# A change to a kernel

A Trainium2 kernel in raw Bass. Each change is traced through the code before it is run; then its result is given, and at the end why.

## The inputs

From the reference program:

~~~python
D_MODEL = 1024
BATCH = 1
SEQ = 256
DEPTH = 2
DEC_BATCH = 8
DEC_SEQ = 4
PAST_LEN = 1024
PAGE_SIZE = 128
N_AB = (DEPTH + 1) // 2
N_C = DEPTH // 2
MLA_HEADS = 8
Q_LORA = 384
KV_LORA = 256
NOPE_DIM = 64
ROPE_DIM = 32
QK_DIM = NOPE_DIM + ROPE_DIM
V_DIM = 64
ROPE_THETA = 10000.0
Q_BLOCK = 128
GLA_HEADS = 4
GLA_DK = 128
GLA_DV = 128
GLA_GATE_RANK = 16
GLA_TAU = 16.0
GLA_CHUNK = 64
S5_GROUP = 16
S5_GROUPS = D_MODEL // S5_GROUP
S5_STATE = 64
DT_MIN = 0.001
DT_MAX = 0.1
D_FF = 4 * D_MODEL
PLE_DIM = 256
EPS = 1e-6
IN_SPLITS = (Q_LORA, KV_LORA, ROPE_DIM, GLA_HEADS * GLA_DK, GLA_HEADS * GLA_DK,
             GLA_HEADS * GLA_DV, GLA_GATE_RANK, GLA_HEADS * GLA_DV)
IN_AB = sum(IN_SPLITS)
MIX_AB = MLA_HEADS * V_DIM + GLA_HEADS * GLA_DV
kernel_name = 'mla_gla_s5_hybrid_step'
~~~

The reference program's inputs, by name, type and shape:

~~~text
x_prompt: float32 [1, 256, 1024]
x_sample: float32 [8, 4, 1024]
cache_ckv: float32 [1, 80, 128, 256]
cache_kpe: float32 [1, 80, 128, 32]
state_gla: float32 [1, 8, 4, 128, 128]
state_s5_re: float32 [1, 8, 64, 64]
state_s5_im: float32 [1, 8, 64, 64]
page_table: int32 [8, 8]
p_prompt: float32 [2, 1, 256, 256]
p_sample: float32 [2, 8, 4, 256]
g_norm_ab: float32 [1, 1024]
w_in_ab: float32 [1, 1024, 2736]
g_qlat: float32 [1, 384]
w_uq: float32 [1, 384, 768]
g_kvlat: float32 [1, 256]
w_ukv: float32 [1, 256, 1024]
g_qh: float32 [1, 96]
g_kh: float32 [1, 96]
w_gla_a2: float32 [1, 16, 512]
b_gla_a: float32 [1, 512]
g_gla_o: float32 [1, 128]
w_out_ab: float32 [1, 1024, 1024]
g_norm_c: float32 [1, 1024]
s5_a_re: float32 [1, 64, 64]
s5_a_im: float32 [1, 64, 64]
s5_log_dt: float32 [1, 64]
s5_b_re: float32 [1, 64, 64, 16]
s5_b_im: float32 [1, 64, 64, 16]
s5_c_re: float32 [1, 64, 16, 64]
s5_c_im: float32 [1, 64, 16, 64]
s5_d: float32 [1, 1024]
w_glu: float32 [1, 1024, 2048]
g_norm_mlp: float32 [2, 1024]
w_up: float32 [2, 1024, 4096]
w_down: float32 [2, 4096, 1024]
g_norm_ple: float32 [2, 1024]
w_ple_gate: float32 [2, 1024, 1024]
w_ple_proj: float32 [2, 256, 1024]
~~~

## The kernel

This version passes the check below. Parts that the changes do not touch are left out, as marked.

~~~python
from contextlib import ExitStack
import numpy as np
import concourse.bass as bass
from concourse import mybir
F32 = mybir.dt.float32
I32 = mybir.dt.int32
ALU = mybir.AluOpType
ACT = mybir.ActivationFunctionType
AX = mybir.AxisListType
P = 128
D, DB = 1024, 8
TP, NS, TS = 256, 8, 4
# ... lines 13 to 16 left out
QB, KB = 3, 2
# ... lines 18 to 24 left out
SB = 32
J = TP // TS + NS
JP = TP // TS
# ... lines 28 to 32 left out
UNITS = (["cq01", "cq2kv0", "kv1x"] + ["gq0", "gq1", "gk0", "gk1", "gv0", "gv1", "gr0", "gr1"]
# ... lines 34 to 37 left out
U = {n: i for i, n in enumerate(UNITS)}
def lay(sizes):
    at, out = 0, {}
# ... lines 41 to 44 left out
CONST, NCONST = lay([("ident", 128), ("tri", 128), ("tri4", 32), ("causal", 384), ("newmask", 32),
                     ("perm", 128), ("cosN", T), ("sinN", T), ("cosC", 256), ("sinC", 256), ("page4", 4),
                     ("seqmask", 8)])
PARAM, NPARAM = lay([("g_ab", 8), ("g_mlp0", 8), ("g_ple0", 8), ("g_c", 8), ("g_mlp1", 8), ("g_ple1", 8),
# ... lines 49 to 57 left out
class Groups:
    def __init__(self):
        self.of = {}
        self.order = {"main": 0, "side": 0}
        self.freed = [0] * 8
    def add(self, name, kind, readers=1):
        n = self.order[kind]
        bank = n % 4 + (4 if kind == "side" else 0)
        self.of[name] = (kind, bank, n + 1, self.freed[bank], readers)
        self.order[kind] += 1
        self.freed[bank] += readers
def plan():
    g = Groups()
    side = lambda name, r=1: g.add(name, "side", r)
    main = lambda name, r=1: g.add(name, "main", r)
# ... lines 73 to 85 left out
        for tt in range(3):
# ... lines 87 to 102 left out
    for tt in range(2):
# ... lines 104 to 121 left out
    for tt in range(3):
# ... lines 123 to 146 left out
    main("ol0", 2)
    pairs(26, NP)
    side("mT1")
    side("mB1", 2)
    side("l1")
    main("ol1", 2)
    side("oa")
    for i in range(8):
        main(("out", i))
# ... lines 156 to 165 stand in the diff
        side(("ss", 1 + 3 * L))
        for i in range(FB):
            main(("up", L, i), 2)
        if L == 0:
            for i in range(8):
                side(("G", i), 4)
            for i in range(16):
                side(("BT", i))
        for i in range(8):
            main(("down", L, i))
        side(("ss", 2 + 3 * L))
        for i in range(8):
            main(("proj", L, i))
            main(("gate", L, i), 1)
    return g
def program(nc, ins, outs):
    g = plan()
    ctx = ExitStack()
    with ctx:
        sb = lambda name, n, dt=F32: ctx.enter_context(nc.sbuf_tensor(name, [P, n], dt))
        sem = lambda name: ctx.enter_context(nc.semaphore(name))
        ring = [sb(f"ring{i}", UNIT) for i in range(RING)]
        hT = sb("hT", DB * T)
        nT = sb("nT", DB * T)
        sq = sb("sq", 4 * T)
        rs = sb("rs", T)
        const = sb("const", NCONST)
        par = sb("par", NPARAM)
# ... lines 194 to 199 stand in the diff
        tmp = sb("tmp", 600)
        PS = [ctx.enter_context(nc.psum_tensor(f"ps{i}", [P, 512], F32)) for i in range(8)]
        def view(buf, offset, size, **shape):
            v = buf[:, offset:offset + size]
            if shape:
                keys = list(shape)
                v = v.rearrange("p (" + " ".join(keys) + ") -> p " + " ".join(keys), **{k: shape[k] for k in keys})
            return v
        ab = lambda name, **s: view(arena, *AB[name], **s)
        s5 = lambda name, **s: view(arena, *S5A[name], **s)
        cst = lambda name, **s: view(const, *CONST[name], **s)
        prm = lambda name, **s: view(par, *PARAM[name], **s)
        bc = lambda ap, shape: ap.broadcast_to(shape)
        h3 = view(hT, 0, DB * T, b=DB, t=T)
        n3 = view(nT, 0, DB * T, b=DB, t=T)
# ... lines 215 to 230 left out
        S = ab("S", k=NPG, b=NS, c=32)
# ... lines 232 to 253 left out
        at = kto
# ... lines 255 to 283 left out
        mix = n3
        Bre, Bim = s5("Bre", s=SB, i=4, c=32), s5("Bim", s=SB, i=4, c=32)
        Cre, Cim = s5("Cre", s=SB, i=5, c=32), s5("Cim", s=SB, i=5, c=32)
        toep = s5("toep", s=SB, i=4, c=32)
        a2 = s5("a2", f=FB, t=T)
        to0, a20, b0 = S5A["toep"][0], S5A["a2"][0], S5A["Bre"][0]
        braw = [view(arena, to0 + 512 * i, 512, s=SB, c=16) for i in range(2)]
# ... lines 291 to 308 stand in the diff
         unstack_in, out_done) = sems("const_in params_in x_in w_in lin_in p_in0 p_in1 kpe_in table_in wukT_in s5raw_in x0_in "
                                      "stack_in unstack_in out_done")
        main_ready, side_ready, sumsq_step, atto_half, cpage_used = sems("main_ready side_ready sumsq_step atto_half cpage_used")
        dve_step, act_step = sems("dve_step act_step")
        (ones_set, ga_one, qbd_zero, s5_zero, toep_zero, sq_ready, n_ready, cqn_ready, ckvn_ready, kpeg_ready, kpe_squared, kper_ready, qh_ready, kh_ready,
# ... lines 314 to 325 stand in the diff
        page_in = [sem(f"page_in{i}") for i in range(4)]
        table2_in = sem("table2_in")
        cpage_in = [sem(f"cpage_in{i}") for i in range(SLOTS)]
        evacuated = [sem(f"evacuated{i}") for i in range(8)]
        block = ctx.enter_context(nc.Block())
        def result(eng, name):
            kind, bank, n = g.of[name][:3]
            eng.wait_ge(main_ready if kind == "main" else side_ready, n)
            return PS[bank]
        def bank_of(name):
            return evacuated[g.of[name][1]]
        def copied(eng, name, n=None):
            _, bank, _, before, readers = g.of[name]
            eng.wait_ge(evacuated[bank], before + (readers if n is None else n))
        def unit_done(u):
            n = UNITS[u]
            last = {"cq01": "cq1", "cq2kv0": "ckv0", "kv1x": "ga"}.get(n)
            if last is None:
# ... lines 344 to 351 left out
                elif n[:4] == "down":
                    last = ("down", int(n[4]), int(n[6:]) // 2)
                elif n[:4] == "proj":
                    last = ("proj", int(n[4]), 7)
                elif n[:4] == "gate":
                    last = ("gate", int(n[4]), 2 * int(n[6:]) + 1)
# ... lines 358 to 363 stand in the diff
            sp.dma_start(par[:, :], ins["param"]).then_inc(params_in, 16)
            sp.dma_start(hT[:, :], ins["x"]).then_inc(x_in, 16)
            sp.dma_start(table2[0:1, :], ins["table"]).then_inc(table2_in, 16)
            def weights(lo, hi):
                for u in range(lo, hi):
                    if u >= RING:
                        sp.wait_ge(main_ready, unit_done(u - RING))
                    sp.dma_start(ring[u % RING][:, :], ins["stream"][u]).then_inc(unit_in[u % RING], 16)
            def page(n):
                return sp.value_load(table2[0:1, n:n + 1], min_val=0, max_val=POOL - 1)
            def page_pairs(lo, hi):
                for p in range(lo, hi):
                    if p >= 4:
                        sp.wait_ge(side_ready, g.of[("sc", p - 4)][2])
                    for j in range(2):
                        sp.dma_start(pages[:, p % 4, j].rearrange("p k n -> p (k n)"),
                                     ins["ckvT"][bass.ds(page(2 * p + j), 1)].rearrange("o p n -> (o p) n")).then_inc(page_in[p % 4], 16)
            def value_pages(lo, hi):
                for n in range(lo, hi):
                    m = n - SLOTS
                    if m >= 0:
                        sp.wait_ge(cpage_used, m + 1 if m < 31 else m)
                    if m >= 31:
                        sp.wait_ge(main_ready, g.of["ol0"][2])
                    sp.dma_start(cpages[:, n % SLOTS], ins["ckv"][bass.ds(page(n), 1)].rearrange("o p n -> (o p) n")).then_inc(cpage_in[n % SLOTS], 16)
            first = U["up0_0"] + 1
            weights(0, first)
            sp.wait_ge(table2_in, 16)
            sp.wait_ge(main_ready, g.of["kpss"][2])
            page_pairs(0, 22)
            sp.wait_ge(gmix_ready, GH)
            copied(sp, ("su", GH - 1, 1))
            value_pages(0, SLOTS)
            page_pairs(22, 30)
# ... lines 398 to 404 stand in the diff
                pool.memset(ones[:, i * P:(i + 1) * P], v).then_inc(ones_set, 1)
            pool.memset(eps[:, :], EPS).then_inc(ones_set, 1)
            pool.memset(ga[0:32, :], 1.0).then_inc(ga_one, 1)
            pool.memset(ab("qbd"), 0.0).then_inc(qbd_zero, 1)
            pool.memset(ab("qpe"), 0.0).then_inc(qbd_zero, 1)
            pool.dma_start(table[0:1, :], ins["table"]).then_inc(table_in, 16)
# ... lines 411 to 413 left out
            for i in range(NG):
                for j in range(4):
                    pg = page(i // 2, 4 * (i % 2) + j)
                    pool.dma_start(kpe[32 * j:32 * j + 32, i, :], ins["kpeT"][bass.ds(pg, 1)].rearrange("o p k -> (o p) k")).then_inc(kpe_in, 16)
            pool.dma_start(arena[:, 0:AB["cqn"][0]], ins["wu"]).then_inc(w_in, 16)
            pool.dma_start(arena[:, So + 1024:So + 2048], ins["wukT"]).then_inc(wukT_in, 16)
            pool.dma_start(lin[0:17, :], ins["lin"]).then_inc(lin_in, 16)
            pool.dma_start(pT[:, :], ins["p"][0]).then_inc(p_in0, 16)
            pool.wait_ge(ckvn_ready, 1)
            pool.dma_start(outs["ckv"], ab("ckvn")).then_inc(out_done, 16)
            copied(pool, "kpe")
            pool.dma_start(outs["kpe"], kpen[64:96, :]).then_inc(out_done, 16)
            pool.wait_ge(main_ready, g.of[("att", H - 1)][2])
            for h in range(GH + 1):
                if h >= 2:
                    copied(pool, ("su", h - 2, 0))
                    copied(pool, ("su", h - 2, 1))
                    pool.dma_start(outs["gla_s"][h - 2], s0[h % 2].rearrange("p b v -> p (b v)")).then_inc(s0_out[h % 2], 16)
                if h < GH:
                    if h >= 2:
                        pool.wait_ge(s0_out[h % 2], 16 * (h // 2))
                    pool.dma_start(s0[h % 2].rearrange("p b v -> p (b v)"), ins["s0"][h]).then_inc(s0_in[h % 2], 16)
            for h in range(GH):
                copied(pool, ("gs", h, 1))
            for h in range(GH):
                pool.dma_start(outs["gla_p"][h], st[:, h, 3]).then_inc(out_done, 16)
            copied(pool, ("su", GH - 1, 0))
            copied(pool, ("su", GH - 1, 1))
            pool.dma_start(outs["gla_s"][GH - 1], s0[(GH - 1) % 2].rearrange("p b v -> p (b v)")).then_inc(s0_out[(GH - 1) % 2], 16)
            copied(pool, "oa")
            pool.wait_ge(out_done, 16 * (2 + GH))
            for i in range(2):
                pool.wait_ge(s0_out[i], 16 * GH // 2)
            for i, n in enumerate(("b_re", "b_im")):
                pool.dma_start(arena[:, to0 + 512 * i:to0 + 512 * i + 512], ins[n]).then_inc(s5raw_in, 16)
            for i, n in enumerate(("c_re", "c_im")):
                pool.dma_start(arena[:, to0 + 1024 + 512 * i:to0 + 1536 + 512 * i], ins[n]).then_inc(s5raw_in, 16)
# ... lines 451 to 474 stand in the diff
        @block.tensor
        def _(pe):
            def bank(name):
                _, b, _, before, _ = g.of[name]
                if before:
                    pe.wait_ge(evacuated[b], before)
                return PS[b]
            def ready(ins, name):
                ins.then_inc(main_ready if g.of[name][0] == "main" else side_ready, 1)
            def unit(name):
                u = U[name]
                pe.wait_ge(unit_in[u % RING], 16 * (u // RING + 1))
                return ring[u % RING]
            def sumsq(k):
                ps = bank(("ss", k))
                for b in range(DB):
                    pe.wait_ge(sq_ready, 8 * k + b + 1)
# ... lines 492 to 496 left out
            def project(name, w, col, m, width, rhs, wait=None, base=0, off=0, blocks=DB, last=True, first=True):
# ... lines 498 to 506 left out
            def norm_wait(k):
                return lambda b: pe.wait_ge(n_ready, 8 * k + b + 1)
# ... lines 509 to 586 left out
            ident = cst("ident")
# ... lines 588 to 594 left out
            for h in range(H):
                mm = pe.matmul(ps[0:TN, h * TN:h * TN + TN], kh[0:QK, h, TP:T], qh[0:QK, h, TP:T], start=h == 0, stop=h == H - 1,
                               skip_group_check=True)
# ... lines 598 to 625 left out
            for q in range(4):
                for k in range(KB):
                    at = (q * KB + k) * 64
# ... lines 629 to 696 left out
            for h in range(GH):
# ... lines 698 to 709 left out
                for c in range(1, NCH):
                    mm = pe.matmul(ps[:, GC * c:GC * c + GC], st[:, h, c - 1], qb[:, h, GC * c:GC * c + GC], start=False, stop=c == NCH - 1,
                                   skip_group_check=True)
# ... lines 713 to 731 left out
            def weighted_values(c):
# ... lines 733 to 741 left out
                for n in range(32 * c, 32 * c + 32):
                    pe.wait_ge(cpage_in[n % SLOTS], 16 * (n // SLOTS + 1))
                    b, kk = n // NPG, n % NPG
                    for k in range(KB):
                        at = P * k + 32 * (b - 4 * c)
# ... lines 747 to 793 left out
            def s5_matrices():
                pe.wait_ge(b_copied, 16)
                pe.wait_ge(c_copied, 20)
                for i in range(8):
                    ps = bank(("G", i))
                    for s in range(4):
                        for n, (bm, cm) in enumerate(((Bre, Cre), (Bim, Cim))):
                            blk = 4 * i + s
# ... lines 802 to 810 left out
            def ple(L):
# ... lines 812 to 814 left out
                for i in range(8):
                    project(("proj", L, i), wp, P * i, P, D, lambda k: p3[:, k], blocks=2)
                    if i % 2 == 0:
                        w = unit(f"gate{L}_{i // 2}")
                    project(("gate", L, i), w, P * (i % 2), P, 256, nk, norm_wait(2 + 3 * L) if i == 0 else None)
            mlp(0)
            ple(0)
            sumsq(3)
# ... lines 823 to 829 stand in the diff
                        blk = 2 * i + s
# ... lines 831 to 849 stand in the diff
                project(("glu_a", i), w, 0, P, 256, nk)
                project(("glu_g", i), w, P, P, 256, nk)
            mlp(1)
            ple(1)
        @block.scalar
        def _(act):
            step = [0]
            def link(ins):
                step[0] += 1
                ins.then_inc(act_step, 1)
                act.wait_ge(act_step, step[0])
            def squares(k):
                for b in range(DB):
# ... lines 863 to 870 left out
                    act.activation(sq3[:, b % 4], h3[:, b], ACT.Square).then_inc(sq_ready, 1)
# ... lines 872 to 885 left out
            act.activation(kpen[64:96, :], ps[64:96, 0:T], ACT.Copy).then_inc(bank_of("kpe"), 1)
            ps = result(act, "ga")
            act.wait_ge(ga_one, 1)
            act.activation(ga[0:16, :], ps[0:16, 0:T], ACT.Copy).then_inc(bank_of("ga"), 1)
            copied(act, "kpe")
            act.activation(sq96k[64:96], bc(kpen[64:96, :].unsqueeze(1), [32, H, T]), ACT.Square).then_inc(kpe_squared, 1)
            rsqrt(tA, "cqss", scale=1.0 / (QB * P))
            rsqrt(tB, "ckvss", scale=1.0 / (KB * P))
            for i in range(GH):
                ps = result(act, ("gq", i))
                act.activation(gq[:, i], ps[:, 0:T], ACT.Copy, scale=float(GD) ** -0.5).then_inc(bank_of(("gq", i)), 1)
# ... lines 897 to 912 left out
            for tt in range(2):
                ps = result(act, ("v", tt))
                act.activation(vtok[:, tt], ps[:, :], ACT.Copy).then_inc(bank_of(("v", tt)), 1)
            ps = result(act, "ctok")
            act.activation(ab("ctok")[0:TN, :], ps[0:TN, 0:256], ACT.Copy).then_inc(bank_of("ctok"), 1)
# ... lines 918 to 928 left out
            for h in range(H):
# ... lines 930 to 936 left out
                if h >= 2:
                    if h % 2 == 0:
                        act.wait_ge(atto_half, h // 2)
                    else:
                        act.wait_ge(main_ready, g.of[("atto", (h - 2) // 2)][2])
                act.activation(pTt[:, h % 2], ps[:, 0:384], ACT.Copy).then_inc(bank_of(("attT", h)), 1)
# ... lines 943 to 959 left out
            for h in range(GH):
                ps = result(act, ("ktok", h))
                act.activation(ktok[:, h, 0:TP], ps[:, 0:TP], ACT.Copy).then_inc(bank_of(("ktok", h)), 1)
                act.activation(ktok[0:TN, h, TP:384], ps[0:TN, TP:384], ACT.Copy).then_inc(bank_of(("ktok", h)), 1)
# ... lines 964 to 977 left out
            def weights(c):
                copied(act, f"mB{c}")
                act.activation(S[:, :, 4 * c:4 * c + 4], S[:, :, 4 * c:4 * c + 4], ACT.Exp, scale=SCALE).then_inc(p_all, 1)
                new = ab("snew")[0:TN, P * c:P * c + P]
                act.activation(new, new, ACT.Exp, scale=SCALE).then_inc(p_all, 1)
# ... lines 983 to 1003 left out
            act.wait_ge(out_done, 16 * (2 + GH))
            act.activation(cf(0), prm("log_dt"), ACT.Exp).then_inc(s5_exp, 1)
# ... lines 1006 to 1008 left out
            act.activation(cf(4), cf(1), ACT.Exp).then_inc(s5_sin, 1)
            act.activation(cf(5), cf(2), ACT.Sin).then_inc(s5_sin, 1)
            act.activation(cf(6), cf(2), ACT.Sin, scale=0.5).then_inc(s5_sin, 1)
            table_with_exp_and_ln()
            act.wait_ge(s5_zero, 1)
            for e in range(4):
# ... lines 1015 to 1018 left out
                for r, dst in enumerate((Bre, Bim)):
                    for half in range(2):
                        lo = 64 * half
                        act.activation(dst[lo:lo + 64, :, 3 - e, 16 * half:16 * half + 16], src[r][lo:lo + 64], ACT.Copy).then_inc(b_copied, 1)
# ... lines 1023 to 1035 left out
            for i in range(8):
                ps = result(act, ("G", i))
                copied(act, ("G", i), 2)
                for k in (2, 3):
                    act.activation(toep[32 * k:32 * k + 32, 4 * i:4 * i + 4, k:4], ps[0:32, :].rearrange("p (s i c) -> p s i c", s=4, i=4)[:, :, 0:4 - k],
                                   ACT.Copy).then_inc(bank_of(("G", i)), 1)
            for i in range(0, 16, 2):
                ps = result(act, ("BT", i))
                act.activation(Bre[:, 2 * i:2 * i + 4].rearrange("p s i c -> p (s i c)"), ps[:, :], ACT.Copy).then_inc(bank_of(("BT", i)), 1)
            squares(2)
            rsqrt(rs[:, :], ("ss", 2))
# ... lines 1047 to 1060 stand in the diff
            rsqrt(rs[:, :], ("ss", 4))
            for i in range(FB):
                relu(1, i)
            squares(5)
            rsqrt(rs[:, :], ("ss", 5))
            gates(16, [("gate", 1, i) for i in range(8)])
        @block.vector
        def _(dve):
            step = [0]
            V = nc.vector
            def link(ins):
                step[0] += 1
                ins.then_inc(dve_step, 1)
                dve.wait_ge(dve_step, step[0])
            def norm(k, gain):
                copied(dve, ("ss", k))
                for b in range(DB):
# ... lines 1078 to 1081 left out
                    V.scalar_tensor_tensor(o, x, gain[:, b:b + 1], r, ALU.mult, ALU.mult).then_inc(n_ready, 1)
# ... lines 1083 to 1085 left out
            for i in range(3):
                ps = result(dve, f"cq{i}")
                copied(dve, f"cq{i}", 1)
                V.tensor_scalar(cqn[:, i], ps[:, 0:T], prm("g_qlat")[:, i:i + 1], None, ALU.mult).then_inc(bank_of(f"cq{i}"), 1)
            for i in range(2):
                ps = result(dve, f"ckv{i}")
                copied(dve, f"ckv{i}", 1)
                V.tensor_scalar(ckvn[:, i], ps[:, 0:T], prm("g_kvlat")[:, i:i + 1], None, ALU.mult).then_inc(bank_of(f"ckv{i}"), 1)
            for name, n, x, done in (("cqss", QB, cqn, cqn_ready), ("ckvss", KB, ckvn, ckvn_ready)):
                copied(dve, name)
                V.tensor_tensor(x, x, bc((tA if n == QB else tB).unsqueeze(1), [P, n, T]), ALU.mult).then_inc(done, 1)
# ... lines 1097 to 1107 left out
            V.tensor_scalar(ab("kpe"), ab("kpe"), prm("g_kpe"), None, ALU.mult).then_inc(ckpe_scaled, 1)
            dve.wait_ge(ckpe_scaled, 1)
            kpc = ab("kpe", c=4, b=2, n=256)
            for c in range(4):
# ... lines 1112 to 1114 left out
                V.tensor_tensor(krt[:, c % 2], ps[:, :].rearrange("p (b n) -> p b n", b=2), bc(cst("sinC").unsqueeze(1), [P, 2, 256]), ALU.mult).then_inc(bank_of(("krotc", c)), 1)
                link(V.tensor_tensor(kpc[:, c], kpc[:, c], bc(cst("cosC").unsqueeze(1), [P, 2, 256]), ALU.mult))
                copied(dve, ("krotc", c))
                V.tensor_tensor(kpc[:, c], kpc[:, c], krt[:, c % 2], ALU.add).then_inc(ckpe_ready, 1)
# ... lines 1119 to 1124 left out
            for h in range(H):
                ps = result(dve, ("q", h))
                copied(dve, ("q", h), 1)
                V.tensor_scalar(qh[0:QK, h], ps[0:QK, 0:T], prm("g_qh")[0:QK], None, ALU.mult).then_inc(bank_of(("q", h)), 1)
            copied(dve, "kpe")
            V.tensor_scalar(kh[64:96, 0], kpen[64:96, :], prm("g_kh")[64:96], None, ALU.mult).then_inc(kpeg_ready, 1)
            for h in range(H):
                ps = result(dve, ("k", h))
                copied(dve, ("k", h), 1)
                V.tensor_scalar(kh[0:NOPE, h], ps[0:NOPE, 0:T], prm("g_kh")[0:NOPE], None, ALU.mult).then_inc(bank_of(("k", h)), 1)
# ... lines 1135 to 1154 left out
            V.tensor_tensor(kh[64:96], r96[64:96], bc(tB[64:96].unsqueeze(1), [32, H, T]), ALU.mult).then_inc(kh_ready, 1)
# ... lines 1156 to 1168 left out
            for h in range(H):
                V.tensor_tensor(snew[0:TN, :, h], ps[0:TN, TN * h:TN * h + TN].rearrange("p (b t) -> p b t", t=TS), nm, ALU.add).then_inc(bank_of("snew"), 1)
            def key_sums(lo, hi):
                for p in range(lo, hi):
                    b, k = p // 4, 2 * (p % 4)
                    for j in range(2):
                        copied(dve, ("ke", p, j))
                        V.tensor_reduce(ssq[:, (k + j) * NS + b], ksq[:, j], AX.X, ALU.add).then_inc(ksum_ready, 1)
# ... lines 1177 to 1231 left out
            for h in range(GH):
                for c in range(NCH):
                    name = ("gs", h, c % 2)
                    ps = result(dve, name)
                    add = ps[:, P * (c // 2):P * (c // 2) + P]
# ... lines 1237 to 1242 left out
            for h in range(GH):
# ... lines 1244 to 1249 left out
                V.tensor_scalar(ogt[:, h], ps[:, 0:T], prm("g_o"), None, ALU.mult).then_inc(bank_of(("go", h)), 1)
# ... lines 1251 to 1256 left out
                for c in range(2):
                    ps = result(dve, ("su", h, c))
                    V.tensor_tensor(s0[h % 2][:, 4 * c:4 * c + 4], s0[h % 2][:, 4 * c:4 * c + 4], ps[:, :].rearrange("p (b v) -> p b v", v=GD),
                                    ALU.add).then_inc(bank_of(("su", h, c)), 1)
            def four(x, c):
                return x[:, :, 4 * c:4 * c + 4]
            def key_squares(c):
# ... lines 1264 to 1266 left out
                ss = ssq.rearrange("p (k b) h -> p k b h", b=NS)
                kp = kpss.rearrange("p (k b) -> p k b", b=NS)
                V.tensor_tensor(four(ss, c), four(ss, c), bc(four(kp, c).unsqueeze(3), [P, NPG, 4, H]), ALU.add).then_inc(ssq_ready, 1)
# ... lines 1270 to 1279 left out
            def maxima(c):
                ps = result(dve, f"mT{c}")
                V.tensor_reduce(stat[:, c:c + 1], ps[:, 0:P], AX.X, ALU.max).then_inc(bank_of(f"mT{c}"), 1)
                copied(dve, f"mT{c}")
                V.tensor_scalar(diag[:, P * c:P * c + P], cst("ident"), stat[:, c:c + 1], None, ALU.mult).then_inc(diag_ready, 1)
            def less_maxima(c):
                ps = result(dve, f"mB{c}")
                Sc = four(S, c).rearrange("p k b c -> p k (b c)")
                V.tensor_tensor(Sc, Sc, bc(ps[:, 0:P].unsqueeze(1), [P, NPG, P]), ALU.subtract).then_inc(bank_of(f"mB{c}"), 1)
                new = ab("snew")[0:TN, P * c:P * c + P]
                V.tensor_tensor(new, new, ps[0:TN, 0:P], ALU.subtract).then_inc(bank_of(f"mB{c}"), 1)
# ... lines 1291 to 1317 left out
            def add_to_h(names):
                for i, n in enumerate(names):
                    ps = result(dve, n)
                    V.tensor_tensor(h3[:, i], h3[:, i], ps[:, 0:T], ALU.add).then_inc(bank_of(n), 1)
# ... lines 1322 to 1326 left out
            def gated(base, values, gates, permuted=False):
                for i in range(8):
# ... lines 1329 to 1338 left out
                    V.tensor_tensor(h, h, x, ALU.add).then_inc(h_gated, 1)
            add_to_h([("out", i) for i in range(8)])
            norm(1, prm("g_mlp0"))
            def s5_prepare():
# ... lines 1343 to 1347 left out
                t0, t1 = tA[:, 0:32], tA[:, 32:64]
# ... lines 1349 to 1356 left out
                V.tensor_scalar(cf(2), cf(2), 3.1415925, -3.1415925, ALU.min, ALU.max).then_inc(s5_angle, 1)
                up(0, range(0, 2))
                dve.wait_ge(s5_sin, 3)
                tt(cf(6), cf(6), cf(6), ALU.mult)
                link(V.tensor_scalar(cf(6), cf(6), -2.0, 1.0, ALU.mult, ALU.add))
                lr, li, l2r, l2i, l4r, l4i = (cf(i) for i in range(7, 13))
                tt(lr, cf(4), cf(6), ALU.mult)
                tt(li, cf(4), cf(5), ALU.mult)
                for (pr, pi), (xr, xi) in (((l2r, l2i), (lr, li)), ((l4r, l4i), (l2r, l2i))):
                    tt(t0, xr, xr, ALU.mult)
                    tt(t1, xi, xi, ALU.mult)
                    tt(pr, t0, t1, ALU.subtract)
                    tt(t0, xr, xi, ALU.mult)
# ... lines 1370 to 1375 stand in the diff
                link(V.reciprocal(cf(13), cf(13)))
                link(V.tensor_scalar(cf(14), lr, -1.0, None, ALU.add))
                tt(t0, cf(14), are, ALU.mult)
                tt(t1, li, aim, ALU.mult)
                tt(cf(15), t0, t1, ALU.add)
                tt(cf(15), cf(15), cf(13), ALU.mult)
                tt(t0, li, are, ALU.mult)
                tt(t1, cf(14), aim, ALU.mult)
                tt(t0, t0, t1, ALU.subtract)
                tt(cf(14), t0, cf(13), ALU.mult)
                def cmul(out, x, cr, ci, done):
                    cr, ci = (bc(c.unsqueeze(2), [P, SB, 16]) for c in (cr, ci))
# ... lines 1388 to 1392 left out
                    V.tensor_tensor(out[1], t16[0], t16[1], ALU.add).then_inc(done, 1)
# ... lines 1394 to 1402 left out
                V.tensor_copy(t0[:, 0:1], cf(0)[:, 0:1]).then_inc(c_power, 1)
# ... lines 1404 to 1410 left out
                    up(0, range(10 + 2 * e, 12 + 2 * e))
            s5_prepare()
            up(0, range(20, FB))
            dve.wait_ge(toep_zero, 1)
            for i in range(8):
                ps = result(dve, ("G", i))
# ... lines 1417 to 1422 stand in the diff
            add_to_h([("down", 0, i) for i in range(8)])
# ... lines 1424 to 1454 stand in the diff
            up(1, range(FB))
            add_to_h([("down", 1, i) for i in range(8)])
            norm(5, prm("g_ple1"))
            gated(16, [("proj", 1, i) for i in range(8)], [("gate", 1, i) for i in range(8)])
def constants():
    c = np.zeros((P, NCONST), np.float32)
    def put(name, rows, a):
        at, n = CONST[name]
        c[rows, at:at + n] = a
    p = np.arange(P)
    put("ident", slice(None), np.eye(P))
    put("tri", slice(None), (p[:, None] <= p[None, :]) & (p[:, None] // GC == p[None, :] // GC))
# ... lines 1467 to 1492 left out
def arrays(a):
# ... lines 1494 to 1503 left out
    at = np.cumsum([0, 384, 256, 32, 512, 512, 512, 16, 512])
# ... lines 1505 to 1538 left out
    put("s5_d", np.tile(a["s5_d"][0].reshape(SB, 32).T, (4, 1)))
# ... lines 1540 to 1546 left out
    states = lambda w: w.reshape(SB, P, 16).transpose(1, 0, 2).reshape(P, -1)
    r = {
        "const": constants(), "param": par, "x": blocks(x.T), "stream": np.stack(stream),
        "table": a["page_table"].reshape(1, -1),
        "wu": np.concatenate(wu, 1),
        "p": np.stack([blocks(np.concatenate([a["p_prompt"][i][0], a["p_sample"][i].reshape(TN, -1)], 0).T) for i in range(2)]),
        "kpeT": a["cache_kpe"][0].transpose(0, 2, 1),
        "ckvT": a["cache_ckv"][0].reshape(pool, PAGE, KB, P).transpose(0, 3, 2, 1).reshape(pool, P, KB * PAGE),
        "ckv": a["cache_ckv"][0],
        "lin": np.concatenate([a["w_gla_a2"][0], a["b_gla_a"]], 0),
        "wukT": ukv[:, :, :NOPE].reshape(256, 4, P).transpose(2, 1, 0).reshape(P, -1),
# ... lines 1558 to 1564 stand in the diff
        "s5_p": (P, 64), "s5_s": (P, 512)}
def kernel(**inputs):
    import concourse.bacc as bacc
    from concourse.bass_utils import run_bass_kernel_spmd
    nc = bacc.Bacc("TRN2", target_bir_lowering=False, num_devices=1)
    data = arrays(inputs)
    ins = {k: nc.dram_tensor(f"in_{k}", v.shape, mybir.dt.from_np(v.dtype), kind="ExternalInput").ap() for k, v in data.items()}
    outs = {k: nc.dram_tensor(f"out_{k}", s, F32, kind="ExternalOutput").ap() for k, s in OUTS.items()}
    program(nc, ins, outs)
    got = run_bass_kernel_spmd(nc, [{f"in_{k}": v for k, v in data.items()}], core_ids=[0]).results[0]
    got = {k: np.asarray(got[f"out_{k}"]) for k in OUTS}
    def tokens(m, b):
# ... lines 1577 to 1585 left out
~~~

## The check

Each version is built for the chip and then run in the instruction-level simulator with its race detector on. The run must end, and the outputs must be finite and agree with the reference within bounds. A version can fail by a data race, a semaphore race, a deadlock, NaN or inf, wrong values, a read of memory that it has not written, or a refusal by the build. The simulator fills memory that was never written with NaN and refuses most reads of bytes that still belong to an earlier tile. The race detector takes semaphore waits and drains, with what follows from them, as order. Queue order serves between TensorE's matmuls and transposes, except in the row-tile case below; on another engine it does not order a compute instruction's write after an earlier compute instruction's read, whatever the distance. It also counts as data races, when nothing orders them, two engines on one PSUM bank and 32-partition quadrant, reads included; two matmuls from different row tiles of one tiling mode into one bank and quadrant; and two Pool instructions in which different Q7 cores both read or both write the same 16 partitions, the cores being counted from each operand's start partition. A wait on an engine's compute instruction covers its earlier compute instructions. Most reads of SBUF or PSUM bytes last written under another tensor's name are refused, padding included.

## Change 1, to the kernel above

~~~diff
--- before.py
+++ after.py
@@ -156,10 +156,12 @@
     for L in range(2):
         if L == 1:
             side(("ss", 3))
-            for i in range(16):
-                main(("v5", i))
-            for i in range(8):
-                main(("y5", i))
+            for i in range(-3, 8):
+                for j in range(2):
+                    if i + 3 < 8:
+                        main(("v5", 2 * i + 6 + j), 4)
+                if i >= 0:
+                    main(("y5", i))
             for i in range(8):
                 main(("glu_a", i))
                 main(("glu_g", i))
@@ -194,6 +196,7 @@
         ones = sb("ones", 4 * P)
         pT = sb("pT", 2 * T)
         eps = sb("eps", 1)
+        act_mark = sb("act_mark", 1)
         table = sb("table", NS * NPG, I32)
         table2 = sb("table2", NS * NPG, I32)
         arena = sb("arena", NARENA)
@@ -291,18 +294,23 @@
         craw = [view(arena, to0 + 1024 + 512 * i, 512, s=SB, c=16) for i in range(2)]
         cur = [view(arena, to0 + 2048 + 512 * i, 512, s=SB, c=16) for i in range(2)]
         t16 = [view(arena, to0 + 3072 + 512 * i, 512, s=SB, c=16) for i in range(2)]
-        vb = view(arena, a20, J * 64, j=J, r=2, s=SB)
-        ustk = view(arena, a20 + J * 64, SB * J, s=SB, j=J)
-        X = view(arena, b0, 2 * SB * J, r=2, s=SB, j=J)
+        ustk = view(arena, a20, SB * J, s=SB, j=J)
+        to = a20 + SB * J
+        rcos, rsin, mag = (view(arena, to + SB * JP * i, SB * JP, s=SB, j=JP) for i in range(3))
+        rt = [view(arena, to + SB * JP * 2 + 1024 * i, 1024) for i in range(2)]
+        vs0 = to + 3 * SB * JP
+        vs = view(arena, vs0, 512, r=2, s=SB, b=NS)
+        fin0 = vs0 + 512
+        fin = view(arena, fin0, 64, r=2, s=SB)
+        X = view(arena, b0, 2 * SB * 128, r=2, s=SB, j=128)
+        x0v = view(pT, 0, 512, r=2, s=SB, b=NS)
+        zq = [view(nT, 512 * i, 512, r=2, s=4, j=JP) for i in range(2)]
+        zs = [view(nT, 1024 + 512 * i, 512, r=2, s=4, j=JP) for i in range(2)]
+        zt = view(tmp, 0, 512, r=2, s=4, j=JP)
+        pq = [view(sq, 512 * i, 512, r=2, s=4, j=JP) for i in range(2)]
+        xt = view(sq, 0, 1024, o=2, r=2, s=SB, b=NS)
         coef = s5("coef")
         cf = lambda i: coef[:, 32 * i:32 * (i + 1)]
-        xs0 = a20 + J * 64 + SB * J
-        fin0 = xs0 + 512 + 1024
-        prod = view(arena, fin0 + 64, 128, o=2, r=2, s=SB)
-        fin = view(arena, fin0, 64, r=2, s=SB)
-        part = view(arena, fin0 + 192, 64, r=2, s=SB)
-        xs = view(arena, a20 + J * 64 + SB * J, 512, r=2, s=SB, b=NS)
-        xt = view(arena, a20 + J * 64 + SB * J + 512, 1024, o=2, r=2, s=SB, b=NS)
         def sems(names):
             return [sem(n) for n in names.split()]
         (const_in, params_in, x_in, w_in, lin_in, p_in0, p_in1, kpe_in, table_in, wukT_in, s5raw_in, x0_in, stack_in,
@@ -314,12 +322,12 @@
          qbd_ready, qpe_ready, negmax_ready, p_exp, p_ready, softplus_ready, lg_ready, diff_ready, decay_ready, gla_ready,
          vmask_ready, gmix_ready, ckpe_squared, ckpe_scaled, ckpe_ready, m_ready, diag_ready, p_all, states_ready, ksum_ready, ssq_ready, kfactor_ready,
          gate_exp, h_gated, s5_exp, s5_sin, s5_lambda, s5_angle, b_power, c_power, b_copied, c_copied, pow_done, x_start, scan_ready,
-         y_ready, gelu_ready, final_ready, cpow_used) = sems(
+         gelu_ready, pool_step, rotation_ready, turned_back, toep_d, x_ready) = sems(
             "ones_set ga_one qbd_zero s5_zero toep_zero sq_ready n_ready cqn_ready ckvn_ready kpeg_ready kpe_squared kper_ready qh_ready kh_ready "
             "qbd_ready qpe_ready negmax_ready p_exp p_ready softplus_ready lg_ready diff_ready decay_ready gla_ready "
             "vmask_ready gmix_ready ckpe_squared ckpe_scaled ckpe_ready m_ready diag_ready p_all states_ready ksum_ready ssq_ready kfactor_ready "
             "gate_exp h_gated s5_exp s5_sin s5_lambda s5_angle b_power c_power b_copied c_copied pow_done x_start scan_ready "
-            "y_ready gelu_ready final_ready cpow_used")
+            "gelu_ready pool_step rotation_ready turned_back toep_d x_ready")
         unit_in = [sem(f"unit_in{i}") for i in range(RING)]
         s0_in = [sem(f"s0_in{i}") for i in range(2)]
         s0_out = [sem(f"s0_out{i}") for i in range(2)]
@@ -358,6 +366,16 @@
                 else:
                     last = ("glu_g", int(n[3:]))
             return g.of[last][2]
+        def stack(eng, tokens):
+            for i in tokens:
+                for q in range(4):
+                    eng.dma_start(ustk[32 * i:32 * i + 32].rearrange("p (b q) j -> p b q j", q=4)[:, :, q],
+                                  n3[32 * q:32 * q + 32, :, i * J:(i + 1) * J]).then_inc(stack_in, 16)
+        def unstack(eng, tokens):
+            for i in tokens:
+                for q in range(4):
+                    eng.dma_start(n3[32 * q:32 * q + 32, :, i * J:(i + 1) * J],
+                                  ustk[32 * i:32 * i + 32].rearrange("p (b q) j -> p b q j", q=4)[:, :, q]).then_inc(unstack_in, 16)
         @block.sync
         def _(sp):
             sp.dma_start(const[:, :], ins["const"]).then_inc(const_in, 16)
@@ -398,7 +416,12 @@
             value_pages(SLOTS, 32)
             page_pairs(30, NP)
             value_pages(32, NS * NPG)
-            weights(first, len(UNITS))
+            weights(first, U["glu4"] + 1)
+            sp.wait_ge(n_ready, 32)
+            stack(sp, range(2))
+            sp.wait_ge(gelu_ready, 8)
+            unstack(sp, range(2))
+            weights(U["glu4"] + 1, len(UNITS))
         @block.gpsimd
         def _(pool):
             for i, v in enumerate((1.0 / 1024, 1.0 / 96, 1.0 / 128, 1.0)):
@@ -451,24 +474,62 @@
             pool.memset(arena[:, b0:to0], 0.0).then_inc(s5_zero, 1)
             pool.wait_ge(c_copied, 20)
             pool.memset(arena[:, to0:to0 + SB * 128], 0.0).then_inc(toep_zero, 1)
+            for i in range(8):
+                pool.wait_ge(main_ready, g.of[("down", 0, i)][2])
+            pool.wait_ge(s5_lambda, 1)
+            step = [0]
+            def link(ins):
+                step[0] += 1
+                ins.then_inc(pool_step, 1)
+                pool.wait_ge(pool_step, step[0])
+            tt = lambda o, x, y, op: link(pool.tensor_tensor(o, x, y, op))
+            small = [rt[i][:, 0:32] for i in range(2)]
+            def squared(out, x):
+                tt(small[0], x[0], x[0], ALU.mult)
+                tt(small[1], x[1], x[1], ALU.mult)
+                tt(out[0], small[0], small[1], ALU.subtract)
+                tt(small[0], x[0], x[1], ALU.mult)
+                tt(out[1], small[0], small[0], ALU.add)
+            power = [(cf(0), cf(1)), (cf(2), cf(3))]
+            squared(power[0], (cf(6), cf(5)))
+            squared(power[1], power[0])
+            for _ in range(2):
+                tt(cf(4), cf(4), cf(4), ALU.mult)
+            link(pool.memset(rcos[:, :, 0:1], 1.0))
+            link(pool.memset(rsin[:, :, 0:1], 0.0))
+            n, at = 1, 1
+            while n < JP:
+                pr, pi = (bc(x.unsqueeze(2), [P, SB, n]) for x in power[at])
+                a, b = (rt[i][:, 0:SB * n].rearrange("p (s n) -> p s n", n=n) for i in range(2))
+                for out, cr, ci, op in ((rcos, pr, pi, ALU.subtract), (rsin, pi, pr, ALU.add)):
+                    tt(a, rcos[:, :, 0:n], cr, ALU.mult)
+                    tt(b, rsin[:, :, 0:n], ci, ALU.mult)
+                    tt(out[:, :, n:2 * n], a, b, op)
+                n *= 2
+                if n < JP:
+                    squared(power[1 - at], power[at])
+                at = 1 - at
+            link(pool.tensor_copy(mag, bc(cf(4).unsqueeze(2), [P, SB, JP])))
+            pool.memset(mag[:, :, 0:1], 0.0).then_inc(rotation_ready, 1)
             pool.wait_ge(main_ready, g.of[("proj", 0, 7)][2])
+            pool.dma_start(pT[:, 0:512], ins["x0"]).then_inc(x0_in, 16)
+            for i in range(8):
+                blk = slice(4 * i, 4 * i + 4)
+                pool.wait_ge(scan_ready, i + 1)
+                if i == 0:
+                    pool.wait_ge(sq_ready, 32)
+                    copied(pool, ("ss", 3))
+                z = zs[i % 2]
+                pool.tensor_tensor(pq[0], z, bc(rcos[:, blk].unsqueeze(1), [P, 2, 4, JP]), ALU.mult)
+                pool.memset(X[:, :, blk, 0:1], 0.0)
+                link(pool.tensor_tensor(pq[1], z, bc(rsin[:, blk].unsqueeze(1), [P, 2, 4, JP]), ALU.mult))
+                pool.tensor_tensor(X[:, 0, blk, 1:JP + 1], pq[0][:, 0], pq[1][:, 1], ALU.subtract)
+                link(pool.tensor_tensor(X[:, 1, blk, 1:JP + 1], pq[0][:, 1], pq[1][:, 0], ALU.add))
+                pool.tensor_copy(fin[:, :, blk], X[:, :, blk, JP]).then_inc(turned_back, 1)
+            pool.wait_ge(states_ready, 1)
+            pool.dma_start(outs["s5_p"], arena[:, fin0:fin0 + 64]).then_inc(out_done, 16)
+            pool.dma_start(outs["s5_s"], arena[:, vs0:vs0 + 512]).then_inc(out_done, 16)
             pool.dma_start(pT[:, :], ins["p"][1]).then_inc(p_in1, 16)
-            pool.wait_ge(n_ready, 32)
-            for i in range(4):
-                for q in range(4):
-                    pool.dma_start(ustk[32 * i:32 * i + 32].rearrange("p (b q) j -> p b q j", q=4)[:, :, q],
-                                   n3[32 * q:32 * q + 32, :, i * J:(i + 1) * J]).then_inc(stack_in, 16)
-            pool.wait_ge(main_ready, g.of[("v5", 15)][2])
-            for r in range(2):
-                pool.dma_start(X[:, r, :, JP:J], ins["x0"][r].rearrange("p (s b) -> p s b", b=NS)).then_inc(x0_in, 16)
-            pool.wait_ge(gelu_ready, 8)
-            for i in range(4):
-                for q in range(4):
-                    pool.dma_start(n3[32 * q:32 * q + 32, :, i * J:(i + 1) * J],
-                                   ustk[32 * i:32 * i + 32].rearrange("p (b q) j -> p b q j", q=4)[:, :, q]).then_inc(unstack_in, 16)
-            pool.wait_ge(states_ready, 2)
-            pool.dma_start(outs["s5_p"], arena[:, fin0:fin0 + 64]).then_inc(out_done, 16)
-            pool.dma_start(outs["s5_s"], arena[:, xs0:xs0 + 512]).then_inc(out_done, 16)
             pool.wait_ge(h_gated, 24)
             pool.dma_start(outs["y"], hT[:, :]).then_inc(out_done, 16)
             pool.wait_ge(out_done, 16 * (2 + GH + 2 + 1))
@@ -823,7 +884,10 @@
             pe.wait_ge(stack_in, 256)
             for i in range(16):
                 copied(pe, ("BT", i))
-            for i in range(16):
+            for i in range(8):
+                copied(pe, ("G", i))
+            pe.wait_ge(toep_d, 1)
+            def inputs(i):
                 ps = bank(("v5", i))
                 for s in range(2):
                     for r, bm in enumerate((Bre, Bim)):
@@ -831,19 +895,24 @@
                         mm = pe.matmul(ps[:, (2 * s + r) * J:(2 * s + r) * J + J], bm[:, blk].rearrange("p i c -> p (i c)"), ustk[:, blk],
                                        start=s == 0 and r == 0, stop=s == 1 and r == 1, skip_group_check=True)
                 ready(mm, ("v5", i))
-            pe.wait_ge(scan_ready, 1)
-            pe.wait_ge(x0_in, 32)
-            for i in range(8):
-                copied(pe, ("G", i))
-            for i in range(8):
+            def outputs(i):
                 ps = bank(("y5", i))
+                for s in range(4):
+                    pe.matmul(ps[:, s * J:s * J + J], toep[:, 4 * i + s].rearrange("p i c -> p (i c)"), ustk[:, 4 * i + s],
+                              start=s == 0, stop=False, skip_group_check=True)
+                pe.wait_ge(x_ready, i + 1)
                 for s in range(4):
                     blk = 4 * i + s
                     o = ps[:, s * J:s * J + J]
-                    pe.matmul(o, Cre[:, blk, 1:5].rearrange("p i c -> p (i c)"), X[:, 0, blk], start=s == 0, stop=False, skip_group_check=True)
-                    pe.matmul(o, Cim[:, blk, 1:5].rearrange("p i c -> p (i c)"), X[:, 1, blk], start=False, stop=False, skip_group_check=True)
-                    mm = pe.matmul(o, toep[:, blk].rearrange("p i c -> p (i c)"), ustk[:, blk], start=False, stop=s == 3, skip_group_check=True)
+                    pe.matmul(o, Cre[:, blk, 1:5].rearrange("p i c -> p (i c)"), X[:, 0, blk, 0:J], start=False, stop=False, skip_group_check=True)
+                    mm = pe.matmul(o, Cim[:, blk, 1:5].rearrange("p i c -> p (i c)"), X[:, 1, blk, 0:J], start=False, stop=s == 3, skip_group_check=True)
                 ready(mm, ("y5", i))
+            for i in range(-3, 8):
+                if i + 3 < 8:
+                    inputs(2 * i + 6)
+                    inputs(2 * i + 7)
+                if i >= 0:
+                    outputs(i)
             pe.wait_ge(unstack_in, 256)
             for i in range(8):
                 w = unit(f"glu{i}")
@@ -1047,14 +1116,26 @@
             gates(0, [("gate", 0, i) for i in range(8)])
             squares(3)
             rsqrt(rs[:, :], ("ss", 3))
-            act.wait_ge(stack_in, 256)
-            for i in range(0, 16, 2):
+            act.wait_ge(n_ready, 32)
+            stack(act, range(2, 4))
+            act.wait_ge(x0_in, 16)
+            def sample_inputs(i):
                 ps = result(act, ("v5", i))
-                act.activation(vb[:, :, :, 2 * i:2 * i + 2].rearrange("p j r s -> p s r j"), ps[:, 0:4 * J].rearrange("p (s r j) -> p s r j", s=2, r=2),
+                act.activation(vs[:, :, 2 * i:2 * i + 2], ps[:, 0:4 * J].rearrange("p (s r j) -> p r s j", s=2, r=2)[:, :, :, JP:J],
                                ACT.Copy).then_inc(bank_of(("v5", i)), 1)
-            for i in range(8):
+            for i in range(-3, 8):
+                if i + 3 < 8:
+                    sample_inputs(2 * i + 6)
+                    sample_inputs(2 * i + 7)
+                if i >= 0:
+                    act.wait_ge(turned_back, i + 1)
+                    act.activation(X[:, :, 4 * i:4 * i + 4, JP:J], x0v[:, :, 4 * i:4 * i + 4], ACT.Copy).then_inc(x_ready, 1)
+                    ps = result(act, ("y5", i))
+                    act.activation(ustk[:, 4 * i:4 * i + 4], ps[:, 0:4 * J].rearrange("p (s j) -> p s j", s=4), ACT.Gelu_apprx_tanh).then_inc(bank_of(("y5", i)), 1)
+            for i in range(4, 8):
                 copied(act, ("y5", i))
-                act.activation(ustk[:, 4 * i:4 * i + 4], ustk[:, 4 * i:4 * i + 4], ACT.Gelu_apprx_tanh).then_inc(gelu_ready, 1)
+            act.activation(act_mark[:, :], eps[:, :], ACT.Copy).then_inc(gelu_ready, 8)
+            unstack(act, range(2, 4))
             table_with_exp_and_ln()
             gates(8, [("glu_g", i) for i in range(8)])
             squares(4)
@@ -1370,6 +1451,7 @@
                     tt(pi, t0, t0, ALU.add)
                 for i, (x, s) in enumerate(((l4r, 1.0), (l4i, -1.0), (l4i, 1.0), (l4r, 1.0))):
                     link(V.tensor_scalar(cf(16 + i), x, s, None, ALU.mult))
+                V.tensor_copy(t0[:, 0:1], cf(0)[:, 0:1]).then_inc(s5_lambda, 1)
                 tt(t0, are, are, ALU.mult)
                 tt(t1, aim, aim, ALU.mult)
                 tt(cf(13), t0, t1, ALU.add)
@@ -1417,6 +1499,12 @@
                 for k in (0, 1):
                     V.tensor_copy(toep[32 * k:32 * k + 32, 4 * i:4 * i + 4, k:4], ps[0:32, :].rearrange("p (s i c) -> p s i c", s=4, i=4)[:, :, 0:4 - k]
                                   ).then_inc(bank_of(("G", i)), 1)
+            for i in range(8):
+                copied(dve, ("G", i))
+            for s in range(SB):
+                t = toep[:, s].rearrange("p i c -> p (i c)")
+                w = V.scalar_tensor_tensor(t, cst("ident"), prm("s5_d")[:, s:s + 1], t, ALU.mult, ALU.add)
+            w.then_inc(toep_d, 1)
             for i in range(1, 16, 2):
                 ps = result(dve, ("BT", i))
                 V.tensor_copy(Bim[:, 2 * i - 2:2 * i + 2].rearrange("p s i c -> p (s i c)"), ps[:, :]).then_inc(bank_of(("BT", i)), 1)
@@ -1424,31 +1512,41 @@
             norm(2, prm("g_ple0"))
             gated(0, [("proj", 0, i) for i in range(8)], [("gate", 0, i) for i in range(8)])
             norm(3, prm("g_c"))
-            for i in range(1, 16, 2):
-                ps = result(dve, ("v5", i))
-                V.tensor_copy(vb[:, :, :, 2 * i:2 * i + 2].rearrange("p j r s -> p s r j"), ps[:, 0:4 * J].rearrange("p (s r j) -> p s r j", s=2, r=2)
-                              ).then_inc(bank_of(("v5", i)), 1)
+            dve.wait_ge(rotation_ready, 1)
+            dve.wait_ge(stack_in, 256)
+            for i in range(8):
+                z = zq[i % 2]
+                for j in range(2):
+                    name = ("v5", 2 * i + j)
+                    ps = result(dve, name)
+                    copied(dve, name, 1)
+                    blk = slice(4 * i + 2 * j, 4 * i + 2 * j + 2)
+                    v = ps[:, 0:4 * J].rearrange("p (s r j) -> p r s j", s=2, r=2)[:, :, :, 0:JP]
+                    two = slice(2 * j, 2 * j + 2)
+                    V.tensor_tensor(z[:, :, two], v, bc(rcos[:, blk].unsqueeze(1), [P, 2, 2, JP]), ALU.mult).then_inc(bank_of(name), 1)
+                    for r in range(2):
+                        V.tensor_tensor(zt[:, r, two], v[:, 1 - r], rsin[:, blk], ALU.mult).then_inc(bank_of(name), 1)
+                for j in range(2):
+                    copied(dve, ("v5", 2 * i + j))
+                V.tensor_tensor(z[:, 0], z[:, 0], zt[:, 0], ALU.add)
+                link(V.tensor_tensor(z[:, 1], z[:, 1], zt[:, 1], ALU.subtract))
+                if i >= 2:
+                    dve.wait_ge(turned_back, i - 1)
+                flat = lambda x: x.rearrange("p s j -> p (s j)")
+                for r in range(2):
+                    w = V.tensor_tensor_scan(flat(zs[i % 2][:, r]), flat(mag[:, 4 * i:4 * i + 4]), flat(z[:, r]), 0.0, ALU.mult, ALU.add)
+                    if r == 0:
+                        link(w)
+                w.then_inc(scan_ready, 1)
+            M = coef[:, 16 * 32:20 * 32].rearrange("p (o r s) -> p o r s", o=2, r=2)
+            dve.wait_ge(turned_back, 8)
             for i in range(12, 16):
-                copied(dve, ("v5", i))
-            M = coef[:, 16 * 32:20 * 32].rearrange("p (o r s) -> p o r s", o=2, r=2)
-            link(V.memset(X[:, :, :, 0:1], 0.0))
-            for j in range(JP):
-                link(V.tensor_tensor(prod, M, bc(X[:, :, :, j].unsqueeze(1), [P, 2, 2, SB]), ALU.mult))
-                link(V.tensor_tensor(part, prod[:, :, 0], prod[:, :, 1], ALU.add))
-                if j < JP - 1:
-                    link(V.tensor_tensor(X[:, :, :, j + 1], part, vb[:, j], ALU.add))
-                else:
-                    V.tensor_tensor(fin, part, vb[:, j], ALU.add).then_inc(states_ready, 1)
-            dve.wait_ge(x0_in, 32)
+                copied(dve, ("v5", i), 1)
             for o in range(2):
-                link(V.tensor_tensor(xt[:, o], X[:, :, :, JP:J], bc(M[:, o].unsqueeze(3), [P, 2, SB, NS]), ALU.mult))
-            link(V.tensor_tensor(xs, xt[:, :, 0], xt[:, :, 1], ALU.add))
-            V.tensor_tensor(xs, xs, vb[:, JP:J].rearrange("p b r s -> p r s b"), ALU.add).then_inc(states_ready, 1)
-            V.tensor_copy(rs[:, 0:1], rs[:, 1:2]).then_inc(scan_ready, 1)
-            for i in range(8):
-                ps = result(dve, ("y5", i))
-                link(V.tensor_tensor(ustk[:, 4 * i:4 * i + 4], ustk[:, 4 * i:4 * i + 4], bc(prm("s5_d")[:, 4 * i:4 * i + 4].unsqueeze(2), [P, 4, J]), ALU.mult))
-                V.tensor_tensor(ustk[:, 4 * i:4 * i + 4], ustk[:, 4 * i:4 * i + 4], ps[:, 0:4 * J].rearrange("p (s j) -> p s j", s=4), ALU.add).then_inc(bank_of(("y5", i)), 1)
+                link(V.tensor_tensor(xt[:, o], x0v, bc(M[:, o].unsqueeze(3), [P, 2, SB, NS]), ALU.mult))
+            for r in range(2):
+                link(V.tensor_tensor(vs, vs, xt[:, :, r], ALU.add))
+            V.tensor_copy(rs[:, 0:1], rs[:, 1:2]).then_inc(states_ready, 1)
             gated(8, [("glu_a", i) for i in range(8)], [("glu_g", i) for i in range(8)], permuted=True)
             norm(4, prm("g_mlp1"))
             dve.wait_ge(out_done, 16 * (2 + GH + 2))
@@ -1558,7 +1656,7 @@
         "s0": a["state_gla"][0].transpose(1, 2, 0, 3).reshape(GH, P, NS * GD),
         "b_re": states(a["s5_b_re"][0]), "b_im": states(a["s5_b_im"][0]),
         "c_re": states(a["s5_c_re"][0].transpose(0, 2, 1)), "c_im": states(a["s5_c_im"][0].transpose(0, 2, 1)),
-        "x0": np.stack([a[n][0].reshape(NS, SB, P).transpose(2, 1, 0).reshape(P, -1) for n in ("state_s5_re", "state_s5_im")]),
+        "x0": np.concatenate([a[n][0].reshape(NS, SB, P).transpose(2, 1, 0).reshape(P, -1) for n in ("state_s5_re", "state_s5_im")], 1),
     }
     return {k: np.ascontiguousarray(v) for k, v in r.items()}
 OUTS = {"y": (P, DB * T), "ckv": (P, KB * T), "kpe": (32, T), "gla_p": (GH, P, GD), "gla_s": (GH, P, NS * GD),
~~~

### Trace

1. Hunks, in order.
 - Plan: `v5` and `y5` interleaved over main banks 0–3; `v5` has 4 readers.
 - `act_mark`: one new SBUF column.
 - Views: `vb`, `prod`, `part`, `xs` go. `ustk`, `rcos`, `rsin`, `mag`, `rt`, `vs`, `fin` lie over a2, `X` over Bre/Bim, `x0v` over `pT`, `zq`/`zs` over `nT`, `zt` over `tmp`, `pq`/`xt` over `sq`.
 - Semaphores: three removed; `pool_step`, `rotation_ready`, `turned_back`, `toep_d`, `x_ready` added.
 - `stack`/`unstack` helpers, issued from SP (tokens 0–1) and ACT (2–3).
 - Pool: rotation tables, x0 load, turning back, outputs, then `pT` for layer 1.
 - PE: `inputs`/`outputs` interleaved.
 - ACT: sample inputs, x0 copies into `X`, gelu straight from PSUM.
 - DVE: `s5_lambda`, diagonal into `toep`, rotated scan, sample states.
 - `arrays`: x0 concatenated to [128, 512].

2. Sizes. T = 256 + 32 = 288 (TP plus 8·4 samples), J = 72, JP = 64. Over a2 (32·288 = 9216 columns, FB = 32): `ustk` 2304, three tables 6144 → 8448, `vs` → 8960, `fin` → 9024. It fits. `rt` shares the 2048 columns of `mag`; `mag` is written after the last linked use of `rt`. `pq` and `xt` take 1024 of 1152 in `sq`; `zq`+`zs` take 2048 of 2304 in `nT`; `x0v` takes 512 of 576 in `pT`.

3. Does `X` destroy B before PE has used it? Each blk of `X` has 128 columns, as does `Bre[:, blk]` (4·32), so `X[:,0,blk]` is exactly that block, and `X[:,1,blk]` the Bim one if Bim follows Bre (the `S5A` lines are left out). Pool writes blocks 4i..4i+3 after `scan_ready` i+1, hence after results `v5` 2i and 2i+1, the only readers of those blocks. Closed.

4. Bank order. Plan and PE both give v0,v1 | v2,v3 | v4,v5 | v6,v7,y0 | v8,v9,y1 | … Banks: v0=2, v1=3, v2=0, v3=1, v4=2, v5=3, v6=0, v7=1, y0=2, v8=3, v9=0, y1=1. Readers of `v5`: ACT 1 and DVE 1+2, total 4. DVE waits for `before + 1`, which only ACT can supply since DVE's own three come afterwards, so ACT and DVE never read the bank together.

5. Is there a cycle? y0 needs v4 freed: DVE trip 2 reads v4 before its wait `turned_back` 1. `x_ready` 1 needs ACT past samples 6 and 7, whose banks v2, v3 are freed in DVE trip 1, which has no `turned_back` wait. Pool trip i waits only for `scan_ready` i+1 after setup. Trip 3 of DVE needs `turned_back` 2, from scan 1. Last: y7 needs `turned_back` 8, from scan 8, which needs `turned_back` 6. No cycle.

6. Mathematics. `squared` twice makes power[1] the unit phase of λ⁴; doubling for n = 1, 2, …, 32 fills 64 entries. z0 = v0·cos + v1·sin, z1 = v1·cos − v0·sin undoes the phase; `mag` is |λ|⁴ with 0 at j = 0, so the flat scan restarts per block. X0 = cos·s0 − sin·s1 and X1 = cos·s1 + sin·s0, stored at j+1, match the old recurrence; `fin` is X at 64, copied before ACT overwrites column 64 with x0. The D term moves into `toep` as a diagonal. Values agree.

7. Own-engine reuse. `zq[i%2]` is rewritten in trip i+2; the link after the r = 0 scan of trip i+1 covers the r = 1 scan of trip i. `zt` reads are before the link on z1. `zs` is rewritten after `turned_back` i−1, which covers Pool trip i−2. Pool's `pq` is covered by the link on the X1 add. Pool cf(0)–cf(4) writes follow all `down` 0 results, which need the later `up` evacuations of DVE after `s5_prepare`. `tensor_copy` into `t0[:,0:1]` followed by `tt(t0, …)` is two writes by one engine with no read between; the stated rule names a write after a read, so this stays a small doubt.

8. `nT` and `ustk`. DVE waits `stack_in` 256 = (2+2)·4·16 before writing `zq`. `unstack` waits `gelu_ready` 8, and the ACT chain runs through `turned_back` 8, so zq and zs are done. PE reads of `ustk` for block i precede result `y5` i, then ACT writes gelu there. Closed.

9. `pT`. Who reads `x0v`, and when may it be replaced? Writer: `pool.dma_start(pT[:, 0:512], ins["x0"])` after `proj` 0,7, the last layer-0 user. Readers: DVE in `xt[:, o]`, and ACT in `act.activation(X[:, :, 4 * i:4 * i + 4, JP:J], x0v[:, :, 4 * i:4 * i + 4], ACT.Copy).then_inc(x_ready, 1)` for i = 0..7. Next writer: `pool.dma_start(pT[:, :], ins["p"][1])`, behind `pool.wait_ge(states_ready, 1)`.

10. Does `states_ready` cover ACT's eight copies? It is raised by DVE after `dve.wait_ge(turned_back, 8)`, `copied(dve, ("v5", i), 1)` for 12..15, and DVE's own links. The latest ACT instruction these reach is sample 15. On ACT, samples 14 and 15 are taken at i = 4, before the copy for i = 4. So copies i = 0..3 are covered by queue order up to that increment, and copies i = 4..7 are not.

11. Is there another path? `x_ready` is waited on only by PE in `outputs`; `y5` results are read only by ACT; DVE waits on no `y5` before `states_ready`. Pool itself raises `turned_back` 8, which is what releases ACT's last copy, and then waits on DVE alone. The two output DMAs in between carry no wait for ACT, and the printed Pool lines are contiguous. The Trainium skill's architecture page says engines have their own instruction streams and meet only through semaphores; here none joins ACT's reads to the DMA. ACT may be at copy 4 waiting for y5 3's result while DVE finishes. The suspicion holds: the DMA writes `pT[:, 0:576]` while ACT's reads of `x0v[:, :, 16:32]` are unordered with it.

12. Remaining places. `sq`: Pool waits for `("ss", 3)` copied before `pq`; `xt` comes after `turned_back` 8. `vs` goes out after `states_ready`. `toep_d` is waited on by PE before `toep` is read. No other fault shows.

13. Ranking: the `pT` overwrite is missing an order on every schedule, so a detector that goes by semaphore order reports it whatever the timing. Had timing let it through, values would be sound. The `t0` double write is only a doubt, and of the same kind. Forecast: a data race on `pT` between the Pool-issued DMA of `p[1]` and ACT's copies of x0 for i = 4..7.

Verdict before the run: it fails with a data race (chance of passing: 8 in 100).

### Result

The version failed with a data race.

~~~text
RaceCondition: Single-core race (core 0)
WRITE(tmp) without proper synchronization with prior op WRITE(tmp) which is DVE instruction #474, but this WRITE is only synchronized with DVE instructions through #473.
Prior Instruction I-8846 : DVE TensorCopy wait:S[dve_step]>=82 out=[dt.float32@tmp_set:[[600, 128], [1, 1]]] in=[dt.float32@arena_set+31744:[[32736, 128], [1, 1]]]  update:S[s5_lambda]++1
Current Instruction I-8847 : DVE TensorTensor out=[dt.float32@tmp_set:[[600, 128], [1, 32]]] in=[dt.float32@par_set+89:[[185, 128], [1, 32]], dt.float32@par_set+89:[[185, 128], [1, 32]]] op=AluOpType.mult  update:S[dve_step]++1
~~~

## Trying a fix

Step 7 noted it as a doubt: I-8846, DVE #474, writes `t0[:, 0:1]` in `tmp` and raises `s5_lambda`; I-8847, `tt(t0, are, are, ALU.mult)`, is ordered only through #473, by `dve_step` 82. DVE must wait for `s5_lambda`. Steps 9 to 11's unordered `pT` overwrite needs `x_ready` 8.

~~~diff
--- before.py
+++ after.py
@@ -530,4 +530,5 @@
             pool.dma_start(outs["s5_p"], arena[:, fin0:fin0 + 64]).then_inc(out_done, 16)
             pool.dma_start(outs["s5_s"], arena[:, vs0:vs0 + 512]).then_inc(out_done, 16)
+            pool.wait_ge(x_ready, 8)
             pool.dma_start(pT[:, :], ins["p"][1]).then_inc(p_in1, 16)
             pool.wait_ge(h_gated, 24)
@@ -1453,4 +1454,5 @@
                     link(V.tensor_scalar(cf(16 + i), x, s, None, ALU.mult))
                 V.tensor_copy(t0[:, 0:1], cf(0)[:, 0:1]).then_inc(s5_lambda, 1)
+                dve.wait_ge(s5_lambda, 1)
                 tt(t0, are, are, ALU.mult)
                 tt(t1, aim, aim, ALU.mult)
~~~

DVE's wait covers #474, so the next write of `t0` is ordered. Pool's wait for `x_ready` 8 covers all eight ACT reads of `x0v`. Neither wait closes a cycle: DVE's copy depends on nothing later, and Pool has already raised `turned_back` 8, so ACT can finish its copies. No count or space changes. The remaining risk is another fault hidden by this early stop, perhaps through left-out lines; passing is likelier than not. Chance of passing: 75 in 100.

The patched version passed the check.

The run confirms that the two waits together pass the check; no run tested either alone, and the patched version was not run on a chip. `dve.wait_ge(s5_lambda, 1)` cures the reported race. `pool.wait_ge(x_ready, 8)` orders the `pT` load, whose missing order is shown by the code but by no message. This second wait gives up the overlap of that load with ACT's last four x0 copies. Nothing of the change is undone.

## Why change 1 failed

The rule comes from the check: semaphore waits and drains, with what follows from them, give order, and queue order serves between TensorE's matmuls and transposes, except in the row-tile case. The message shows that two VectorE writes to the same bytes fall under it. Before the change, the printed writes of `t0` in the powers and in the `are` products were `tt` calls. The definition of `tt` on DVE is left out, but in the message I-8847 raises `dve_step`, as `link` does, and `link` waits before the next instruction.

For `pT` the rule is the same between queues: a DMA may overwrite a source only after waits that cover every reader, directly or through what follows from them. Before the change x0 went straight into `X`, so `pT` had no such readers when `p[1]` was loaded.

Whether a chip would be harmed by the `t0` pair is unclear: the Trainium skill's VectorE page says that the pipeline flush is no data-visibility fence; the cases it measures are stale reads, and this pair is two writes.

The trace in hindsight. The verdict was right, but the forecast named the wrong place: steps 9 to 11 decided it on `pT`, and the run stopped on `tmp`.

Step 7 met the true pair and played it down: "the stated rule names a write after a read". That sentence does not make DVE queue order serve for two writes; the message refutes it. Step 13, "only a doubt", and step 12, "No other fault shows", fall with it.

Step 8, "`unstack` waits `gelu_ready` 8": only SP's does; ACT's follows `copied` on `y5` 4 to 7.

Step 11, "waiting for y5 3's result while DVE finishes", is false: ACT takes that result before samples 14 and 15, which DVE needs for `states_ready`. ACT could instead be waiting for `y5` 4's result, with copies 5 to 7 still to come.

The missing order on `pT` in steps 9 to 11 stands on the printed code.

Step 3, "the only readers of those blocks", passes over `s5_matrices`, whose loop for `G` takes `Bre` and `Bim` too. PE waits for the copies of `G` before the first `v5`, so the conclusion of that step is not harmed. Steps 3 and 4 partly rest on left-out layout and plan lines.

To carry over. When a marker instruction is added on VectorE only to raise a semaphore, check the bytes it touches. Before a later instruction on that engine writes them, or reads those that the marker wrote, this checker needs a drain or a wait that covers the marker.
